# A change to a kernel

A Trainium2 kernel in Tile. Each change is traced through the code before it is run; then its result is given, and at the end why.

## The inputs

From the reference program:

~~~python
D_MODEL = 1024
BATCH = 1
SEQ = 512
DEPTH = 1
GRID_W = 64
CTX_LEN = 256
NORM_EPS = 1e-6
N_MOD = 6
DN_HEADS = 8
DN_HEAD_DIM = 128
DN_WIDTH = DN_HEADS * DN_HEAD_DIM
DN_CHUNK = 64
DN_CONV = 4
HY_WIDTH = 1024
HY_CONV = 3
HY_EMB = 33
HY_BANDS = (HY_EMB - 1) // 2
HY_FILTER_HIDDEN = 64
HY_FAST_DECAY_PCT = 0.3
HY_SLOW_DECAY_PCT = 1.5
HY_DECAY_TARGET = 1e-2
LRU_WIDTH = 1024
LRU_BLOCKS = 8
LRU_BLOCK = LRU_WIDTH // LRU_BLOCKS
LRU_CONV = 4
LRU_C = 8.0
FFN_HIDDEN = 2816
FFN_CONV = 3
N_BRANCH = 3
IN_SIZES = (3 * DN_WIDTH, DN_WIDTH, 4 * DN_HEADS, 3 * HY_WIDTH, LRU_WIDTH, LRU_WIDTH, N_BRANCH * D_MODEL)
N_IN = 3 * DN_WIDTH + DN_WIDTH + 4 * DN_HEADS + 3 * HY_WIDTH + 2 * LRU_WIDTH + N_BRANCH * D_MODEL
kernel_name = 'hybrid_deltanet_hyena_rglru_diffusion_block'
~~~

The reference program's inputs, by name, type and shape:

~~~text
x: float32 [1, 512, 1024]
c: float32 [1, 1024]
ctx: float32 [1, 256, 1024]
c_ctx: float32 [1024]
w_mod: float32 [1, 1024, 6144]
b_mod: float32 [1, 6144]
norm1_g: float32 [1, 1024]
norm2_g: float32 [1, 1024]
w_in: float32 [1, 1024, 12320]
dn_conv_w: float32 [1, 4, 3072]
dn_a_log: float32 [1, 2, 8]
dn_dt_bias: float32 [1, 2, 8]
dn_norm_g: float32 [1, 128]
hy_conv_w: float32 [1, 3, 3072]
hy_conv_b: float32 [1, 3072]
hy_w1: float32 [1, 33, 64]
hy_b1: float32 [1, 64]
hy_f1: float32 [1, 64]
hy_w2: float32 [1, 64, 64]
hy_b2: float32 [1, 64]
hy_f2: float32 [1, 64]
hy_w3: float32 [1, 64, 2048]
hy_bias: float32 [1, 1024]
lru_conv_w: float32 [1, 4, 1024]
lru_conv_b: float32 [1, 1024]
lru_w_a: float32 [1, 2, 8, 128, 128]
lru_b_a: float32 [1, 2, 1024]
lru_w_x: float32 [1, 2, 8, 128, 128]
lru_b_x: float32 [1, 2, 1024]
lru_lambda: float32 [1, 2, 1024]
w_proj_dn: float32 [1, 1024, 1024]
w_proj_hy: float32 [1, 1024, 1024]
w_proj_lru: float32 [1, 1024, 1024]
w_out: float32 [1, 1024, 1024]
ffn_up: float32 [1, 1024, 5632]
ffn_conv_w: float32 [1, 3, 3, 5632]
ffn_down: float32 [1, 2816, 1024]
final_norm_g: float32 [1024]
~~~

## The kernel

This version passes the check below. Parts that the changes do not touch are left out, as marked.

~~~python
import math
from contextlib import ExitStack
import numpy as np
import concourse.bass as bass
import concourse.tile as tile
from concourse import mybir
from concourse._compat import with_exitstack
F32 = mybir.dt.float32
F32R = mybir.dt.float32r
AF = mybir.ActivationFunctionType
ALU = mybir.AluOpType
PSUM = bass.MemoryType.PSUM
DRAM = bass.MemoryType.DRAM
P = 128
D = 1024
NL = 512
NX = 256
NT = NX + NL
KD = D // P
EPS = 1e-6
FFN = 2816
NF = FFN // P
BLK_LX, BLK_LY, BLK_GL = 0, 8, 16
BLK_AB, BLK_Q, BLK_K, BLK_V = 24, 25, 33, 41
BLK_HX0, BLK_HX1, BLK_HV = 49, 57, 65
BLK_GH, BLK_Z, BLK_GD = 73, 81, 89
NBLK = 97
PCOLS = [
# ... lines 29 to 33 left out
POFF = {}
# ... lines 35 to 38 left out
NPC = _o
class Ring:
    def __init__(self, make, kb, offs):
        self.make, self.kb, self.offs, self.i = make, kb, offs, 0
    def __call__(self, shape, dt=F32):
        off = self.offs[self.i % len(self.offs)]
        self.i += 1
        return self.make(off, shape, dt, self.kb)
def seq(off, kb, n):
    return [off + kb * i for i in range(n)]
ARENA = 196
@with_exitstack
def tile_block(ctx: ExitStack, tc: tile.TileContext, I: dict, out: bass.AP, dbg=None, upto=99):
    nc = tc.nc
    sb = ctx.enter_context(tc.tile_pool(name="sb", bufs=1))
    pp = ctx.enter_context(tc.tile_pool(name="pp", bufs=1, space=PSUM))
    dr = ctx.enter_context(tc.tile_pool(name="dr", bufs=1, space=DRAM))
    base = (nc.sbuf_usable_end - ARENA * 1024) // 32 * 32
    regions = {}
    banks = [pp.tile([P, 512], F32, name=f"bank{i}") for i in range(8)]
    def shaped(ap, shape):
        shape = list(shape)
        if len(shape) == 2:
            return ap
        names = "abcde"[:len(shape) - 1]
        return ap.rearrange("p (%s) -> p %s" % (" ".join(names), " ".join(names)),
                            **{n: d for n, d in zip(names[1:], shape[2:])})
    def at(off, shape, dt=F32, kb=None):
        n = int(np.prod(shape[1:]))
        size = int(kb * 256) if kb else n
        assert n <= size and off * 256 + size <= ARENA * 256, (shape, off, kb)
        key = (off, size, dt)
        if key not in regions:
            regions[key] = nc.alloc_sbuf_tensor_at(f"region{len(regions)}", [P, size], dt, offset=base + int(off * 1024)).ap()
        return shaped(regions[key][0:shape[0], 0:n], shape)
    def ring(kb, offs):
        return Ring(at, kb, offs)
    class Banks:
        def __init__(self, ids):
            self.ids, self.i = ids, 0
        def __call__(self, shape=(P, 512)):
            b = banks[self.ids[self.i % len(self.ids)]]
            self.i += 1
            n = int(np.prod(shape[1:]))
            return shaped(b[0:shape[0], 0:n], shape)
    def c1(shape, name, dt=F32):
        return sb.tile(shape, dt, tag=name, bufs=1, name=name)
    def dump(name, ap):
        if dbg is not None and name in dbg:
            nc.sync.dma_start(dbg[name], ap)
    def dbgk(name, i, ap):
        if dbg is not None and name in dbg:
            nc.sync.dma_start(dbg[name][i], ap)
    act = nc.scalar.activation
    stt = nc.vector.scalar_tensor_tensor
    vtt = nc.vector.tensor_tensor
    gtt = nc.gpsimd.tensor_tensor
    mmul = nc.tensor.matmul
    load = nc.sync.dma_start
    pc = c1([P, NPC], "pc")
    load(pc, I["pc"])
    def pv(name):
        o, w = POFF[name]
        return pc[:, o:o + w]
    ones = c1([P, P], "ones")
    nc.gpsimd.memset(ones, 1.0)
    epsc = c1([P, 1], "epsc")
    nc.gpsimd.memset(epsc, EPS)
    nhalf = c1([P, 8], "nhalf")
    nc.gpsimd.memset(nhalf, -0.5)
    ident = c1([P, P], "ident")
    mask = c1([P, 2, 64], "mask")
    wr, wh, wl = ring(4, seq(0, 4, 3)), ring(4, seq(12, 4, 2)), ring(4, seq(20, 4, 2))
    HB = 28
    hh, hl = at(HB, [P, KD, NL], F32R), at(HB + 16, [P, KD, NL], F32R)
    def split(raw, hi, lo, e_hi="pool", e_lo="dve"):
        if e_hi == "act":
            act(hi, raw, AF.Copy)
        elif e_hi == "pool":
            nc.gpsimd.tensor_scalar(hi, raw, 1.0, 0.0, op0=ALU.mult, op1=ALU.add)
        else:
            nc.vector.tensor_copy(hi, raw)
        (vtt if e_lo == "dve" else gtt)(lo, raw, hi.bitcast(F32), op=ALU.subtract)
    def load_w(src, shape=(P, KD, P), e_hi="pool", e_lo="dve"):
        raw = wr(shape)
        load(raw, src)
        hi, lo = wh(shape, F32R), wl(shape, F32R)
        split(raw, hi, lo, e_hi, e_lo)
        return hi, lo
    def mm3(ps, lh, ll, rh, rl, start, stop):
        mmul(ps, lh, rh, start=start, stop=False)
        mmul(ps, lh, rl, start=False, stop=False)
        mmul(ps, ll, rh, start=False, stop=stop)
    def project(w, outs):
        whi, wlo = w
        for k in range(KD):
            for ps, rh, rl in outs:
                mm3(ps, whi[:, k, :], wlo[:, k, :], rh[:, k, :], rl[:, k, :], k == 0, k == KD - 1)
    def softplus(x, o, n, pre):
        e = c1([P, n], pre + "_e")
        s = c1([P, n], pre + "_s")
        q = c1([P, n], pre + "_q")
        act(e, x, AF.Abs)
        act(e, e, AF.Exp, scale=-1.0)
        nc.vector.tensor_scalar(s, e, 2.0, None, op0=ALU.add)
        nc.vector.reciprocal(s, s)
        vtt(s, s, e, op=ALU.mult)
        vtt(e, s, s, op=ALU.mult)
        nc.vector.tensor_scalar(q, e, 1.0 / 17.0, None, op0=ALU.mult)
        for k in range(7, 0, -1):
            stt(q, q, 1.0 / (2 * k + 1), e, op0=ALU.add, op1=ALU.mult)
        stt(q, q, 1.0, s, op0=ALU.add, op1=ALU.mult)
        nc.vector.tensor_scalar(e, x, 0.0, None, op0=ALU.max)
        stt(o, q, 2.0, e, op0=ALU.mult, op1=ALU.add)
    hc = at(60, [P, 2, KD, NX], F32R)
    hch, hcl = hc[:, 0], hc[:, 1]
    mm, dn = Banks([0, 1, 2]), Banks([3, 4, 5, 6, 7])
# ... lines 156 to 186 left out
    for blk in range(16):
# ... lines 188 to 195 left out
        vtt(xk[k], xk[k], rs, op=ALU.mult)
# ... lines 197 to 207 left out
    Hd = dr.tile([4, P, 4, 2, 256], F32, name="Hd")
    C1, C2, C3 = 6.28125, 0.0019350051879882812, 3.0199160050561733e-07
    def rsin(x):
        nc.vector.tensor_scalar(kk, x, 1.0 / (2 * math.pi), 12582912.0, op0=ALU.mult, op1=ALU.add)
        nc.vector.tensor_scalar(kk, kk, -12582912.0, None, op0=ALU.add)
        for cst in (C1, C2, C3):
            stt(x, kk, -cst, x, op0=ALU.mult, op1=ALU.add)
        nc.vector.tensor_scalar(x, x, 3.1415925, -3.1415925, op0=ALU.min, op1=ALU.max)
        act(x, x, AF.Sin)
    for layer in range(2):
        ps = dn([64, 512])
# ... lines 219 to 223 left out
    gtt(w3s, w3[0], w3[1], op=ALU.add)
    gtt(w3d, w3[0], w3[1], op=ALU.subtract)
# ... lines 226 to 261 left out
    mm, dn = Banks([0, 1, 2, 3]), Banks([4, 5, 6, 7])
# ... lines 263 to 266 left out
    ur = ring(2, seq(186, 2, 4))
# ... lines 268 to 275 left out
    lcb = pv("lru_conv_b")
    def conv4(o, parts, w, b=None):
        for ps, off, n in parts:
            if b is None:
                act(o[:, off:off + n], ps, AF.Copy, scale=w[:, 1:2])
            else:
                act(o[:, off:off + n], ps, AF.Identity, scale=w[:, 1:2], bias=b)
            stt(o[:, off + 1:off + n], ps[:, 0:n - 1], w[:, 0:1], o[:, off + 1:off + n], op0=ALU.mult, op1=ALU.add)
            stt(o[:, off:off + n - 1], ps[:, 1:n], w[:, 2:3], o[:, off:off + n - 1], op0=ALU.mult, op1=ALU.add)
            stt(o[:, off:off + n - 2], ps[:, 2:n], w[:, 3:4], o[:, off:off + n - 2], op0=ALU.mult, op1=ALU.add)
    GC = math.sqrt(2.0 / math.pi)
    mgd = dr.tile([8, P, NL], F32, name="mgd")
    gated = dr.tile([4, 8, P, NL], F32, name="gated")
    def lru_in(g):
        w = load_w(I["w_in"][BLK_LX + g])
        pl, px = mm(), mm([P, NX])
        project(w, [(pl, hh, hl), (px, hch, hcl)])
        xs, xsh, xsl = xsr([P, NT]), xshr([P, NT], F32R), xslr([P, NT], F32R)
        conv4(xs, [(px, 0, NX), (pl, NX, NL)], lcw[:, g, :], lcb[:, g:g + 1])
        split(xs, xsh, xsl, "act", "dve")
        return xs, xsh, xsl
    def lru_scan(g, xs, xsh, xsl):
# ... lines 298 to 313 left out
        gtt(II, II, xs.unsqueeze(1).to_broadcast([P, 2, NT]), op=ALU.mult)
# ... lines 315 to 327 left out
        act(RR, RR, AF.Sqrt)
        gtt(II, II, RR, op=ALU.mult)
        scan = nc.vector.tensor_tensor_scan
        scan(A2[:, 0], AA[:, 0], II[:, 0], 0.0, op0=ALU.mult, op1=ALU.add)
        rv = lambda x, lo, hi: x[:, 1, lo:hi][:, ::-1]
        scan(rv(A2, 0, NX), rv(AA, 0, NX), rv(II, 0, NX), 0.0, op0=ALU.mult, op1=ALU.add)
        scan(rv(A2, NX, NT), rv(AA, NX, NT), rv(II, NX, NT), A2[:, 1, 0:1], op0=ALU.mult, op1=ALU.add)
        return A2
    def lru_out(g, A2):
        w = load_w(I["w_in"][BLK_LY + g])
        py = mm()
        project(w, [(py, hh, hl)])
        y, u = yr_([P, NL]), yr_([P, NL])
        act(y, py, AF.Copy)
        act(u, py, AF.Square)
        nc.gpsimd.tensor_scalar(u, u, 0.044715, 1.0, op0=ALU.mult, op1=ALU.add)
        gtt(u, u, y, op=ALU.mult)
        act(u, u, AF.Tanh, scale=GC)
        stt(y, u, 1.0, y, op0=ALU.add, op1=ALU.mult)
        gtt(u, A2[:, 0, NX:], A2[:, 1, NX:], op=ALU.add)
        stt(y, u, 0.5, y, op0=ALU.mult, op1=ALU.mult)
        split(y, olh[:, g, :], oll[:, g, :], "act", "dve")
        dbgk("o_lru", g, y)
    def gate(z_, m):
        blk, func = ((BLK_Z, AF.Silu), (BLK_GD, AF.Sigmoid), (BLK_GH, AF.Sigmoid), (BLK_GL, AF.Sigmoid))[z_]
        w = load_w(I["w_in"][blk + m])
        pg = mm()
        project(w, [(pg, hh, hl)])
        th = ur([P, NL])
        act(th, pg, func)
        load(gated[z_, m], th)
    def branch_out(br, m, th, oh, ol):
        w = load_w(I["w_proj"][br, m])
        po = mm()
        project(w, [(po, oh, ol)])
        vtt(th, th, po, op=ALU.mult)
    nxt = lru_in(0)
    for g in range(8):
# ... lines 366 to 368 left out
        A2 = lru_scan(g, *cur)
        gate(3, g)
        lru_out(g, A2)
    def lru_merge(m):
        th = ur([P, NL])
        load(th, gated[3, m])
        branch_out(2, m, th, olh, oll)
        load(mgd[m], th)
    if upto <= 1:
        for m in range(8):
            lru_merge(m)
        dump("mg", mgd)
        return
    NH, TT = 8, 6
    KQ = [at(108 + 16 * i, [P, 4, 8, 2, 64]) for i in range(2)]
    ksr, knr, kdr = ring(3, seq(140, 3, 2)), ring(3, seq(146, 3, 2)), ring(3, seq(152, 3, 2))
    qsr = ring(2, seq(158, 2, 4))
    dbr = ring(2, seq(166, 2, 4))
    cstB = at(174, [P, 8, P])
    load(cstB, I["c_tok"])
    w = load_w(I["w_in"][BLK_AB])
    pl, px = mm(), mm([P, NX])
    project(w, [(pl, hh, hl), (px, hch, hcl)])
    abr = at(178, [32, NT])
    act(abr[:, 0:NX], px[0:32, :], AF.Copy)
    act(abr[:, NX:], pl[0:32, :], AF.Copy)
    abp = dn([P, TT, 32])
    for i in range(TT):
        nc.tensor.transpose(abp[:, i, :], abr[:, i * P:(i + 1) * P], ident[0:32, 0:32])
    abv = abp.rearrange("p t (d k h) -> p d k t h", d=2, k=2)
    xa, beta, ga, gc, fc = (c1([P, 2, TT, NH], n) for n in ("xa", "beta", "ga", "gc", "fc"))
    for d in range(2):
        vtt(xa[:, d], abv[:, d, 0], pv("dt_bias")[:, d * 8:d * 8 + 8].unsqueeze(1).to_broadcast([P, TT, NH]), op=ALU.add)
        act(beta[:, d], abv[:, d, 1], AF.Sigmoid)
    fl = lambda x: x.rearrange("p d t h -> p (d t h)")
    softplus(fl(xa), fl(ga), 96, "spa")
    nea = c1([P, 16], "nea")
    act(nea, pv("a_log"), AF.Exp)
    nc.vector.tensor_scalar(nea, nea, -1.0, None, op0=ALU.mult)
    for d in range(2):
        vtt(ga[:, d], ga[:, d], nea[:, d * 8:d * 8 + 8].unsqueeze(1).to_broadcast([P, TT, NH]), op=ALU.mult)
    gcp = dn([P, 2, TT, NH])
    for d in range(2):
        mmul(gcp[:, d], cstB[:, d, :], ga[:, d], start=True, stop=True)
    act(gc, gcp, AF.Copy)
    glp = dn([P, 2, TT, NH])
    egp = dn([P, 2, 2, TT, NH])
    for d in range(2):
        mmul(glp[:, d], cstB[:, 2 + d, :], gc[:, d], start=True, stop=True)
        for c in range(2):
            mmul(egp[:, d, c], cstB[:, 4 + d * 2 + c, :], gc[:, d], start=True, stop=True)
    egl = c1([P, 2, 2, TT, NH], "egl")
    act(egl, egp, AF.Exp)
    vtt(fc, glp, gc, op=ALU.subtract)
    act(fc, fc, AF.Exp)
    vtt(fc, fc, beta, op=ALU.mult)
    rsrc = at(181, [P, TT, 2, 2, NH])
    for d in range(2):
        nc.vector.tensor_copy(rsrc[:, :, 0, d, :], gc[:, d])
        act(rsrc[:, :, 1, d, :], gc[:, d], AF.Exp)
    rows = at(182, [32, NT])
    for lo, n in ((0, 4), (4, 2)):
        rp = dn([32, n, P])
        for i in range(n):
            nc.tensor.transpose(rp[:, i, :], rsrc[:, lo + i].rearrange("p k d h -> p (k d h)"), ident)
        act(rows[:, lo * P:(lo + n) * P], rp.rearrange("p n q -> p (n q)"), AF.Copy)
    rowd = dr.tile([2, 2, 12, NH, 64], F32, name="rowd")
    for k in range(2):
        for d in range(2):
            load(rowd[k, d].rearrange("c h i -> h c i"),
                 rows[k * 16 + d * 8:k * 16 + d * 8 + 8, :].rearrange("h (c i) -> h c i", i=64))
    dcw = pv("dn_conv_w").rearrange("p (b j) -> p b j", j=4)
    kdd = dr.tile([2, TT, P, NH, P], F32, name="kdd")
    vd = dr.tile([TT, P, NH, P], F32, name="vd")
    wad = dr.tile([2, TT, P, 2, 512], F32, name="wad")
    qss = c1([P, 4, NH], "qss")
    for h in range(NH):
        w = load_w(I["w_in"][BLK_Q + h])
        pl = mm()
        project(w, [(pl, hh, hl)])
        qs = qsr([P, NL])
        conv4(qs, [(pl, 0, NL)], dcw[:, h, :])
        kqv = KQ[h // 4][:, h % 4]
        act(kqv[:, :, 1, :], qs.rearrange("p (c i) -> p c i", i=64), AF.Silu)
        sq = qsr([P, 4, 2, 64])
        act(sq, kqv.rearrange("p (t c) k i -> p t c k i", c=2)[:, :, ::-1, 1, :], AF.Square)
        qp = dn([P, 4])
        for i in range(4):
            mmul(qp[:, i:i + 1], sq[:, i].rearrange("p c i -> p (c i)"), ones[:, 0:1], start=True, stop=True)
        nc.vector.tensor_copy(qss[:, :, h], qp)
        lru_merge(h)
    KTc = [at(76 + 4 * i, [P, 4, NX]) for i in range(2)]
    M1 = at(84, [P, 2, 4, NH, 64])
    M2 = [at(100 + 4 * d, [P, 2, NH, 64]) for d in range(2)]
    for h in range(NH):
        w = load_w(I["w_in"][BLK_K + h])
        pl, px = mm(), mm([P, NX])
        project(w, [(pl, hh, hl), (px, hch, hcl)])
        ks = ksr([P, NT])
        conv4(ks, [(px, 0, NX), (pl, NX, NL)], dcw[:, 8 + h, :])
        act(ks, ks, AF.Silu)
        kss = sb.tile([P, TT], F32, tag="kss", bufs=3, name=f"kss{h}")
        kn = knr([P, TT, P])
        tps = []
        for lo, n in ((0, 2), (2, 4)):
            tp = dn([P, n, P])
            for i in range(n):
                nc.tensor.transpose(tp[:, i, :], ks[:, (lo + i) * P:(lo + i + 1) * P], ident)
                junk = qsr([P, P])
                act(junk, tp[:, i, :], AF.Square, accum_out=kss[:, lo + i:lo + i + 1])
            tps.append((lo, n, tp))
        nc.vector.tensor_scalar(kss, kss, 1e-6, None, op0=ALU.add)
        gtt(kss, kss, nhalf[:, 0:TT], op=ALU.pow)
        for lo, n, tp in tps:
            vtt(kn[:, lo:lo + n, :], tp, kss[:, lo:lo + n].unsqueeze(2).to_broadcast([P, n, P]), op=ALU.mult)
        for d in range(2):
            kd = kdr([P, TT, P])
            gtt(kd, kn, fc[:, d, :, h].unsqueeze(2).to_broadcast([P, TT, P]), op=ALU.mult)
            load(kdd[d, :, :, h, :].rearrange("t p e -> p t e"), kd)
        for lo, n in ((0, 2), (2, 4)):
            tp = dn([P, n, P])
            for i in range(n):
                nc.tensor.transpose(tp[:, i, :], kn[:, lo + i, :], ident)
            if lo == 0:
                act(KTc[h // 4][:, h % 4, :], tp.rearrange("p n q -> p (n q)"), AF.Copy)
            else:
                act(KQ[h // 4][:, h % 4, :, 0, :], tp.rearrange("p n (c i) -> p (n c) i", i=64), AF.Copy)
    first = {0: [0, 1, 2, 3], 1: [0, 1, 4, 5]}
    second = {0: [4, 5], 1: [2, 3]}
    def mslot(d, i):
        if i in first[d]:
            return M1[:, d, first[d].index(i)]
        return M2[d][:, second[d].index(i)]
    def gram(i):
        if i < 2:
            gp = dn([P, NH, 64])
            for h in range(NH):
                for c in range(2):
                    kt = KTc[h // 4][:, h % 4, (i * 2 + c) * 64:(i * 2 + c + 1) * 64]
                    mmul(gp[c * 64:c * 64 + 64, h, :], kt, kt, start=True, stop=True)
            gps = [(0, 8, gp, None)]
        else:
            gps = []
            for hf in range(2):
                gp = dn([P, 4, 2, 64])
                for h in range(4):
                    for c in range(2):
                        kq = KQ[hf][:, h, (i - 2) * 2 + c]
                        mmul(gp[c * 64:c * 64 + 64, h], kq[:, 0, :], kq, start=True, stop=True)
                gps.append((hf * 4, 4, gp[:, :, 0, :], gp[:, :, 1, :]))
        for d in range(2):
            db = dbr([P, NH, 64])
            for c in range(2):
                load(db[c * 64:c * 64 + 64], rowd[0, d, i * 2 + c].partition_broadcast(64))
            vtt(db, db, gc[:, d, i, :].unsqueeze(2).to_broadcast([P, NH, 64]), op=ALU.subtract)
            vtt(db, db, mask[:, d, :].unsqueeze(1).to_broadcast([P, NH, 64]), op=ALU.min)
            act(db, db, AF.Exp)
            gtt(db, db, beta[:, d, i, :].unsqueeze(2).to_broadcast([P, NH, 64]), op=ALU.mult)
            ms = mslot(d, i)
            if i >= 2:
                at_ = dbr([P, NH, 64])
            for lo, n, g_, a_ in gps:
                vtt(ms[:, lo:lo + n, :], g_, db[:, lo:lo + n, :], op=ALU.mult)
                if a_ is not None:
                    vtt(at_[:, lo:lo + n, :], a_, db[:, lo:lo + n, :], op=ALU.mult)
            if i >= 2:
                load(wad[d, i, :, 1, :], at_.rearrange("p h i -> p (h i)"))
    for i in range(TT):
        gram(i)
    vtr = nc.vector.transpose
    NX_ = [[at(174 + 8 * d, [P, 32, 32]), at(178 + 8 * d, [P, 32, 32])] for d in range(2)]
    tmr = [ring(1, seq(190 + 2 * d, 1, 2)) for d in range(2)]
    def solve(d, tiles, M, dup, eng):
        n = len(tiles)
        N, X = NX_[d]
        tt_ = vtt if eng == "dve" else gtt
        for qd in range(4):
            b = qd % 2
            rows_ = slice(qd * 32, qd * 32 + 32)
            src = M[rows_].rearrange("p t h i -> p (t h) i")[:, :, b * 32:b * 32 + 32].rearrange("p a i -> p i a")
            if dup:
                src = src.unsqueeze(2).to_broadcast([32, 32, 2, 16])
            dst = N[rows_] if d == 0 else N[rows_].rearrange("p j i -> p i j")
            vtr(dst, src)
        nc.gpsimd.memset(X, 0.0)
        nc.gpsimd.memset(X.rearrange("p a b -> p (a b)")[:, ::33], 1.0)
        for j in range(31):
            r = 31 - j
            tmp = tmr[d]([P, r, j + 1])
            tt_(tmp, N[:, j + 1:, j].unsqueeze(2).to_broadcast([P, r, j + 1]),
                X[:, j, 0:j + 1].unsqueeze(1).to_broadcast([P, r, j + 1]), op=ALU.mult)
            tt_(X[:, j + 1:, 0:j + 1], X[:, j + 1:, 0:j + 1], tmp, op=ALU.subtract)
        Wu = N
        for qd in range(4):
            b = qd % 2
            rows_ = slice(qd * 32, qd * 32 + 32)
            xi = X[rows_] if d == 0 else X[rows_].rearrange("p j i -> p i j")
            dst = M[rows_].rearrange("p t h i -> p (t h) i")[:, :, b * 32:b * 32 + 32].rearrange("p a i -> p i a")
            if dup:
                tmp = junkr([P, 32, 32])
                vtr(tmp[rows_].rearrange("p a i -> p i a"), xi)
                nc.vector.tensor_copy(dst, tmp[rows_, 0:16, :].rearrange("p a i -> p i a"))
            else:
                vtr(dst, xi)
            if b == d:
                vtr(Wu[rows_].rearrange("p a j -> p j a"), xi.rearrange("p i j -> p j i"))
        Mv = M.rearrange("p t h i -> p (t h) i")
        Z = X.rearrange("p a b -> p (a b)")
        for half in range(n // 2):
            zp = dn([P, 16, 32])
            rp = dn([P, 16, 32])
            for c in range(2):
                pj = slice(c * 64 + d * 32, c * 64 + d * 32 + 32)
                pi = slice(c * 64 + (1 - d) * 32, c * 64 + (1 - d) * 32 + 32)
                ci = slice((1 - d) * 32, (1 - d) * 32 + 32)
                for a in range(16):
                    e = half * 16 + a
                    mmul(zp[pi, a, :], Mv[pj, e, ci], Wu[pj, e, :], start=True, stop=True)
                act(Z[pi, half * 512:half * 512 + 512], zp[pi].rearrange("p a b -> p (a b)"), AF.Copy)
                for a in range(16):
                    e = half * 16 + a
                    mmul(rp[pj, a, :], Z[pi, e * 32:e * 32 + 32], Mv[pi, e, ci], start=True, stop=True)
                act(Mv[pj, half * 16:half * 16 + 16, ci], rp[pj], AF.Copy, scale=-1.0)
        for a, i in enumerate(tiles):
            load(wad[d, i, :, 0, :], M[:, a].rearrange("p h i -> p (h i)"))
    def value(h):
        w = load_w(I["w_in"][BLK_V + h])
        pl, px = mm(), mm([P, NX])
        project(w, [(pl, hh, hl), (px, hch, hcl)])
        vs = ksr([P, NT])
        conv4(vs, [(px, 0, NX), (pl, NX, NL)], dcw[:, 16 + h, :])
        act(vs, vs, AF.Silu)
        vt = knr([P, TT, P])
        for lo, n in ((0, 2), (2, 4)):
            tp = dn([P, n, P])
            for i in range(n):
                nc.tensor.transpose(tp[:, i, :], vs[:, (lo + i) * P:(lo + i + 1) * P], ident)
            act(vt[:, lo:lo + n, :], tp, AF.Copy)
        load(vd[:, :, h, :].rearrange("t p e -> p t e"), vt)
    junkr = ring(4, seq(158, 4, 2))
    solve(0, first[0], M1[:, 0], False, "dve")
    solve(1, first[1], M1[:, 1], False, "pool")
    for h in range(4):
        value(h)
    solve(0, second[0], M2[0], True, "dve")
    solve(1, second[1], M2[1], True, "pool")
    for h in range(4, 8):
        value(h)
    for nm, x_ in (("kdd", kdd), ("vd", vd), ("rowd", rowd)):
        dump(nm, x_)
    dump("egl", egl)
    if dbg is not None and "wad" in dbg:
        for d in range(2):
            load(dbg["wad"][d, :, :, 0, :], wad[d, :, :, 0, :])
            load(dbg["wad"][d, 2:, :, 1, :], wad[d, 2:, :, 1, :])
    dump("qss", qss)
    dump("KQ", KQ[0])
    if upto <= 2:
        return
    ur = ring(2, [186, 188])
    mm, dn = Banks([0, 1]), Banks([2, 3, 4, 5, 6, 7])
    o = at(60, [P, 4, NH, P])
    S = [at(84 + 4 * d, [P, NH, P]) for d in range(2)]
    war = ring(4, seq(92, 4, 4))
    kdr, vr = ring(4, seq(140, 4, 3)), ring(4, seq(152, 4, 3))
    wqr = ring(4, seq(164, 4, 3))
    egr = ring(2, seq(176, 2, 2))
    rvr = ring(2, seq(180, 2, 3) + [194])
    zer = c1([32, 64], "zer")
    nc.gpsimd.memset(zer, 0.0)
    order = {0: list(range(12)), 1: [3, 2, 1, 0] + list(range(11, 3, -1))}
    tl = {}
    def tile_loads(d, i):
        v, kd = vr([P, NH, P]), kdr([P, NH, P])
        load(v, vd[i])
        load(kd, kdd[d, i])
        n = 1 if i < 2 else 2
        wa = war([P, n, NH, 64])
        load(wa.rearrange("p n h i -> p n (h i)"), wad[d, i, :, 0:n, :])
        return v, kd, wa
    def step(s, d):
        ch = order[d][s]
        i, c = ch // 2, ch % 2
        if i not in tl.get(d, {}):
            tl[d] = {i: tile_loads(d, i)}
        v, kd, wa = tl[d][i]
        rc, rq = slice(c * 64, c * 64 + 64), slice((1 - c) * 64, (1 - c) * 64 + 64)
        lat = i >= 2
        if s:
            eg = egr([P, NH, 64])
            load(eg, rowd[1, d, ch].partition_broadcast(P))
            wq = wqr([P, NH, 2, 64] if lat else [P, NH, 64])
            for hf in range(2):
                hs = slice(hf * 4, hf * 4 + 4)
                if lat:
                    ov = wq[:, hs] if c == 0 else wq[:, hs, ::-1, :]
                    gtt(ov, KQ[hf][:, :, ch - 4], eg[:, hs].unsqueeze(2).to_broadcast([P, 4, 2, 64]), op=ALU.mult)
                else:
                    gtt(wq[:, hs], KTc[hf][:, :, ch * 64:ch * 64 + 64], eg[:, hs], op=ALU.mult)
        A, Bp, rr, vt = [None] * 2, [None] * 2, [None] * 2, [None] * 2
        for hf in range(2):
            hs = slice(hf * 4, hf * 4 + 4)
            if s:
                A[hf] = dn([P, 4, P])
                for h in range(4):
                    hd = hf * 4 + h
                    if lat:
                        mmul(A[hf][:, h, :], wq[:, hd].rearrange("p a i -> p (a i)"), S[d][:, hd, :],
                             start=(h == 0), stop=False)
                    else:
                        mmul(A[hf][rc, h, :], wq[:, hd], S[d][:, hd, :], start=True, stop=True)
                if lat:
                    mmul(A[hf][rc, 0, 0:2], zer, zer[:, 0:2], start=False, stop=True)
                rr[hf] = rvr([P, 4, P])
                vtt(rr[hf][rc], v[rc, hs, :], A[hf][rc], op=ALU.subtract)
                gtt(S[d][:, hs], S[d][:, hs], egl[:, d, c, i, hs].unsqueeze(2).to_broadcast([P, 4, P]), op=ALU.mult)
        for hf in range(2):
            Bp[hf] = dn([P, 4, P])
            for h in range(4):
                rhs = rr[hf][rc, h, :] if s else v[rc, hf * 4 + h, :]
                mmul(Bp[hf][rc, h, :], wa[rc, 0, hf * 4 + h, :], rhs, start=True, stop=True)
            vt[hf] = rvr([P, 4, P])
            act(vt[hf][rc], Bp[hf][rc], AF.Copy)
        for hf in range(2):
            hs = slice(hf * 4, hf * 4 + 4)
            if s < 11:
                p3 = dn([P, 4, P])
                for h in range(4):
                    mmul(p3[:, h, :], kd[rc, hf * 4 + h, :], vt[hf][rc, h, :], start=True, stop=True)
                if s:
                    vtt(S[d][:, hs], S[d][:, hs], p3, op=ALU.add)
                else:
                    act(S[d][:, hs], p3, AF.Copy)
            if lat:
                for h in range(4):
                    mmul(A[hf][rq, h, :], wa[rc, 1, hf * 4 + h, :], vt[hf][rc, h, :], start=False, stop=(h == 3))
                if (ch - 4 < 4) == (d == 0):
                    act(o[rq, i - 2, hs, :], A[hf][rq], AF.Copy)
                else:
                    vtt(o[rq, i - 2, hs, :], o[rq, i - 2, hs, :], A[hf][rq], op=ALU.add)
    modr = dr.tile([2, D], F32, name="modr")
    mod34 = c1([P, 2, 8], "mod34")
    def mod_chunk(q):
        acc = at(190, [P, D])
        for k in range(KD):
            w_ = wr([P, D])
            load(w_, I["w_mod2"][k * P:(k + 1) * P, q * D:(q + 1) * D])
            if k == 0:
                nc.vector.tensor_scalar(acc, w_, cc[:, k, 0:1], None, op0=ALU.mult)
            else:
                stt(acc, w_, cc[:, k, 0:1], acc, op0=ALU.mult, op1=ALU.add)
        if q in (1, 2):
            mp = mm([P, 8])
            for b in range(8):
                mmul(mp[:, b:b + 1], acc[:, b * P:(b + 1) * P], ones[:, 0:1], start=True, stop=True)
            vtt(mod34[:, q - 1], mp, pv("b_mod")[:, 16 + q * 8:24 + q * 8], op=ALU.add)
        else:
            row, brow = wr([1, D]), wr([1, D])
            load(brow, I["b_mod"][:, (2 + q) * D:(3 + q) * D])
            for b in range(2):
                mp = mm([1, 512])
                mmul(mp, ones[:, 0:1], acc[:, b * 512:(b + 1) * 512], start=True, stop=True)
                vtt(row[:, b * 512:(b + 1) * 512], mp, brow[:, b * 512:(b + 1) * 512], op=ALU.add)
            load(modr[0 if q == 0 else 1].unsqueeze(0), row)
    fill = [(z_, m) for z_ in range(3) for m in range(8)]
    for s_ in range(12):
        for d in range(2):
            step(s_, d)
        for z_, m in fill[2 * s_:2 * s_ + 2]:
            gate(z_, m)
        if s_ % 3 == 2:
            mod_chunk(s_ // 3)
    dump("o", o)
    if upto <= 3:
        return
    mm, dn = Banks([0, 1, 2]), Banks([3, 4, 5, 6, 7])
    fb, ib = at(76, [P, 2, 4, 2, 256], F32R), at(92, [P, 2, 4, 2, 256], F32R)
    odh, odl = at(108, [P, KD, NL], F32R), at(124, [P, KD, NL], F32R)
    ur = ring(2, seq(186, 2, 5))
    jkr = ring(0.5, seq(184, 0.5, 4))
    hcw = pv("hy_conv_w").rearrange("p (b j) -> p b j", j=3)
    hcb = pv("hy_conv_b")
    nc.gpsimd.dma_start(fb, I["c_fwd"])
    nc.gpsimd.dma_start(ib, I["c_inv"])
    ohh, ohl = at(108, [P, KD, NL], F32R), at(124, [P, KD, NL], F32R)
    ztr, Hqr = ring(8, [140]), ring(8, [156])
    x0r, zzr = ring(4, [148, 60]), ring(4, [152, 64])
    t2 = ring(2, seq(164, 2, 8))
    pqh_r, pql_r = ring(2, [164, 166, 180, 182]), ring(2, [174, 178, 72, 74])
    def conv3(o_, ps, blk):
        w = hcw[:, blk, :]
        n = NL
        act(o_, ps, AF.Identity, scale=w[:, 1:2], bias=hcb[:, blk:blk + 1])
        stt(o_[:, 1:n], ps[:, 0:n - 1], w[:, 0:1], o_[:, 1:n], op0=ALU.mult, op1=ALU.add)
        stt(o_[:, 0:n - 1], ps[:, 1:n], w[:, 2:3], o_[:, 0:n - 1], op0=ALU.mult, op1=ALU.add)
# ... lines 764 to 785 left out
    def hy_fft(qr, zth, ztl, x0s, zzs, Hq):
# ... lines 787 to 805 left out
        Y = []
        for z_ in range(2):
# ... lines 808 to 820 left out
        for a_, b_, op in ((yr, yr2, ALU.add), (yi, yi2, ALU.subtract), (yr, yr2, ALU.subtract), (yi, yi2, ALU.add)):
# ... lines 822 to 862 left out
    def dn_merge(m):
        th, mg_ = ur([P, NL]), ur([P, NL])
        load(th, gated[1, m])
        load(mg_, mgd[m])
        branch_out(0, m, th, odh, odl)
        gtt(th, th, mg_, op=ALU.add)
        load(mgd[m], th)
# ... lines 870 to 876 left out
    for qr in range(4):
        zth, ztl, x0s, zzs, Hq = hin
        Y = hy_fft(qr, *hin)
# ... lines 880 to 882 left out
    mm, acc4 = Banks([0, 1, 2, 3]), [banks[4 + i] for i in range(4)]
# ... lines 884 to 892 left out
    rs2, rs3 = c1([P, 4], "rs2"), c1([P, 4], "rs3")
    def down(src, k2, nk, half, lh, ll, e_hi="pool", e_lo="dve"):
        whi, wlo = load_w(src[half, k2], (P, 2, 512), e_hi, e_lo)
        for i in range(4):
            tk = slice(i * P, i * P + P)
            for kk_ in range(2):
                k = k2 * 2 + kk_
                mm3(acc4[i], lh(k)[:, tk], ll(k)[:, tk], whi[:, kk_], wlo[:, kk_], k == 0, k == nk - 1)
    def residual(half, row, ss, tmpr_):
        cs_ = slice(half * 512, half * 512 + 512)
        for i in range(4):
            tmp = tmpr_([P, 512])
            vtt(tmp, acc4[i], row[:, cs_], op=ALU.mult)
            vtt(x2[:, i, cs_], x2[:, i, cs_], tmp, op=ALU.add)
            act(tmp, x2[:, i, cs_], AF.Square, accum_out=ss[:, i, half:half + 1])
    def rstd(dst, ss, i):
        vtt(dst[:, i:i + 1], ss[:, i, 0:1], ss[:, i, 1:2], op=ALU.add)
        nc.vector.tensor_scalar(dst[:, i:i + 1], dst[:, i:i + 1], 1.0 / D, EPS, op0=ALU.mult, op1=ALU.add)
        gtt(dst[:, i:i + 1], dst[:, i:i + 1], nhalf[:, 0:1], op=ALU.pow)
# ... lines 912 to 916 left out
        gtt(th, th, mg_, op=ALU.add)
# ... lines 918 to 921 left out
    for k2 in range(4):
        down(I["w_out"], k2, KD, 1, lambda k: mgh[:, k], lambda k: mgl[:, k])
    residual(1, m2, ss2, ur)
    dump("x2", x2)
    if upto <= 5:
        return
    sc2 = c1([P, 8], "sc2")
    stt(sc2, mod34[:, 1], 1.0, pv("norm2_g"), op0=ALU.add, op1=ALU.mult)
    xn = [at(156 + 4 * i, [P, D]) for i in range(4)]
    for i in range(4):
        rstd(rs2, ss2, i)
        nc.vector.tensor_scalar(xn[i], x2[:, i], rs2[:, i:i + 1], None, op0=ALU.mult)
    h2h, h2l = at(108, [P, KD, NL], F32R), at(124, [P, KD, NL], F32R)
    ur = ring(2, seq(180, 2, 8))
    for k0 in range(0, KD, 4):
        tps = [shaped(banks[k0 // 4 * 4 + j if k0 == 0 else 4 + j], (P, 4, P)) for j in range(4)]
        for i in range(4):
            for j in range(4):
                nc.tensor.transpose(tps[j][:, i, :], xn[i][:, (k0 + j) * P:(k0 + j + 1) * P], ident)
        for j in range(4):
            k = k0 + j
            u_ = ur([P, NL])
            act(u_, tps[j].rearrange("p a b -> p (a b)"), AF.Identity, scale=sc2[:, k:k + 1], bias=mod34[:, 0, k:k + 1])
            split(u_, h2h[:, k], h2l[:, k], "act" if j % 2 else "pool", "dve")
    fcw = pv("ffn_conv_w").rearrange("p (b j) -> p b j", j=9)
    offs = seq(60, 2, 8) + seq(92, 2, 8) + seq(76, 2, 8) + seq(140, 2, 20)
    ah = [at(offs[2 * i], [P, NL], F32R) for i in range(NF)]
    al = [at(offs[2 * i + 1], [P, NL], F32R) for i in range(NF)]
    def conv33(u, ps, blk):
        w = fcw[:, blk, :]
        act(u, ps, AF.Copy, scale=w[:, 4:5])
        uv, pv_ = u.rearrange("p (r c) -> p r c", c=64), ps.rearrange("p (r c) -> p r c", c=64)
        for a in range(3):
            for b in range(3):
                if a == 1 and b == 1:
                    continue
                dy, dx = a - 1, b - 1
                ro = slice(max(0, -dy), 8 - max(0, dy))
                ri = slice(max(0, dy), 8 + min(0, dy))
                co = slice(max(0, -dx), 64 - max(0, dx))
                ci = slice(max(0, dx), 64 + min(0, dx))
                stt(uv[:, ro, co], pv_[:, ri, ci], w[:, a * 3 + b:a * 3 + b + 1], uv[:, ro, co], op0=ALU.mult, op1=ALU.add)
    for f in range(NF):
        uu = []
        for v_ in range(2):
            w = load_w(I["ffn_up"][v_ * NF + f], e_hi="act", e_lo="pool" if v_ else "dve")
            ps = mm()
            project(w, [(ps, h2h, h2l)])
            u_ = ur([P, NL])
            conv33(u_, ps, v_ * NF + f)
            uu.append(u_)
        act(uu[0], uu[0], AF.Silu)
        gtt(uu[0], uu[0], uu[1], op=ALU.mult)
        split(uu[0], ah[f], al[f], "act", "dve")
        if f % 2:
            down(I["ffn_down"], f // 2, NF, 0, lambda k: ah[k], lambda k: al[k], "act", "pool")
    residual(0, m5, ss3, ur)
    for k2 in range(NF // 2):
        down(I["ffn_down"], k2, NF, 1, lambda k: ah[k], lambda k: al[k])
    residual(1, m5, ss3, ur)
    for i in range(4):
        rstd(rs3, ss3, i)
        stt(x2[:, i], x2[:, i], rs3[:, i:i + 1], fg, op0=ALU.mult, op1=ALU.mult)
        load(out[0, i * P:(i + 1) * P, :], x2[:, i])
def _chan(a):
    a = np.asarray(a)
    c = a.shape[-1]
    lead = a.shape[:-1]
    a = a.reshape(lead + (c // P, P))
    n = len(lead)
    return np.ascontiguousarray(a.transpose((n + 1, n) + tuple(range(n)))).reshape(P, -1)
def _cols(w, lo, n):
    k = w.shape[0]
    return w[:, lo:lo + n * P].reshape(k // P, P, n, P).transpose(2, 1, 0, 3)
def _hyena_constants():
    f32 = np.float32
    n = NL
    perm = np.concatenate([np.arange(0, n, 2), np.arange(1, n, 2)])
    tt = np.linspace(0.0, 1.0, n, dtype=f32)
    omega = (f32(2.0 * math.pi) * np.arange(n, dtype=f32) / f32(n)).astype(f32)
    bands = np.linspace(1e-4, 15, 16, dtype=f32)
    arg = (bands[None, :] * omega[:, None]).astype(f32).astype(np.float64)
# ... lines 1004 to 1007 left out
    A = {"c_z": z[perm].T.astype(f32),
# ... lines 1009 to 1014 left out
    def hilo(x):
        x = x.astype(f32)
        b = x.view(np.uint32).astype(np.uint64)
        hi = ((b + 0x7FF + ((b >> 12) & 1)) & 0xFFFFF000).astype(np.uint32).view(f32)
        return np.stack([hi, x - hi])
# ... lines 1020 to 1023 left out
def _arrays(inp):
    f = {k: np.asarray(v) for k, v in inp.items()}
    A = {}
# ... lines 1027 to 1057 left out
    half = lambda w: w.reshape(w.shape[0] // (2 * P), 2, P, 2, 512).transpose(3, 0, 2, 1, 4)
# ... lines 1059 to 1075 left out
def kernel(**inputs):
# ... lines 1077 to 1080 left out
    for name, a in _arrays(inputs).items():
        arrays[f"in_{name}_dram"] = a
        aps[name] = nc.dram_tensor(f"in_{name}_dram", a.shape, mybir.dt.from_np(a.dtype), kind="ExternalInput").ap()
    out = nc.dram_tensor("out_0_dram", (1, NL, D), F32, kind="ExternalOutput").ap()
# ... lines 1085 to 1089 left out
~~~

## The check

Each version is built for the chip and then run in the instruction-level simulator with its race detector on. The run must end, and the outputs must be finite and agree with the reference within bounds. A version can fail by a data race, a semaphore race, a deadlock, NaN or inf, wrong values, a read of memory that it has not written, or a refusal by the build. The simulator fills memory that was never written with NaN and refuses most reads of bytes that still belong to an earlier tile. Tile gives a tile its slot at its first write; tiles of one tag take their slots in the order in which the code first writes them, while other ready work may be reordered; a deadlock over slots is found when the kernel is built.

## Change 1, to the kernel above

~~~diff
--- before.py
+++ after.py
@@ -121,9 +121,10 @@
         (vtt if e_lo == "dve" else gtt)(lo, raw, hi.bitcast(F32), op=ALU.subtract)
     def load_w(src, shape=(P, KD, P), e_hi="pool", e_lo="dve"):
         raw = wr(shape)
-        load(raw, src)
         hi, lo = wh(shape, F32R), wl(shape, F32R)
-        split(raw, hi, lo, e_hi, e_lo)
+        with tc.high_priority():
+            load(raw, src)
+            split(raw, hi, lo, e_hi, e_lo)
         return hi, lo
     def mm3(ps, lh, ll, rh, rl, start, stop):
         mmul(ps, lh, rh, start=start, stop=False)
@@ -348,9 +349,9 @@
         stt(y, u, 0.5, y, op0=ALU.mult, op1=ALU.mult)
         split(y, olh[:, g, :], oll[:, g, :], "act", "dve")
         dbgk("o_lru", g, y)
-    def gate(z_, m):
+    def gate(z_, m, e_hi="pool"):
         blk, func = ((BLK_Z, AF.Silu), (BLK_GD, AF.Sigmoid), (BLK_GH, AF.Sigmoid), (BLK_GL, AF.Sigmoid))[z_]
-        w = load_w(I["w_in"][blk + m])
+        w = load_w(I["w_in"][blk + m], e_hi=e_hi)
         pg = mm()
         project(w, [(pg, hh, hl)])
         th = ur([P, NL])
@@ -383,7 +384,8 @@
     KQ = [at(108 + 16 * i, [P, 4, 8, 2, 64]) for i in range(2)]
     ksr, knr, kdr = ring(3, seq(140, 3, 2)), ring(3, seq(146, 3, 2)), ring(3, seq(152, 3, 2))
     qsr = ring(2, seq(158, 2, 4))
-    dbr = ring(2, seq(166, 2, 4))
+    dbr = ring(1, seq(166, 1, 8))
+    NFILL = 10
     cstB = at(174, [P, 8, P])
     load(cstB, I["c_tok"])
     w = load_w(I["w_in"][BLK_AB])
@@ -396,7 +398,7 @@
     for i in range(TT):
         nc.tensor.transpose(abp[:, i, :], abr[:, i * P:(i + 1) * P], ident[0:32, 0:32])
     abv = abp.rearrange("p t (d k h) -> p d k t h", d=2, k=2)
-    xa, beta, ga, gc, fc = (c1([P, 2, TT, NH], n) for n in ("xa", "beta", "ga", "gc", "fc"))
+    xa, beta, ga, gc, ngc, fc = (c1([P, 2, TT, NH], n) for n in ("xa", "beta", "ga", "gc", "ngc", "fc"))
     for d in range(2):
         vtt(xa[:, d], abv[:, d, 0], pv("dt_bias")[:, d * 8:d * 8 + 8].unsqueeze(1).to_broadcast([P, TT, NH]), op=ALU.add)
         act(beta[:, d], abv[:, d, 1], AF.Sigmoid)
@@ -411,6 +413,7 @@
     for d in range(2):
         mmul(gcp[:, d], cstB[:, d, :], ga[:, d], start=True, stop=True)
     act(gc, gcp, AF.Copy)
+    act(ngc, gcp, AF.Copy, scale=-1.0)
     glp = dn([P, 2, TT, NH])
     egp = dn([P, 2, 2, TT, NH])
     for d in range(2):
@@ -458,9 +461,10 @@
         nc.vector.tensor_copy(qss[:, :, h], qp)
         lru_merge(h)
     KTc = [at(76 + 4 * i, [P, 4, NX]) for i in range(2)]
-    M1 = at(84, [P, 2, 4, NH, 64])
-    M2 = [at(100 + 4 * d, [P, 2, NH, 64]) for d in range(2)]
-    for h in range(NH):
+    M1 = [at(84 + 8 * d, [P, 4, NH, 64]) for d in range(2)]
+    M3 = at(100, [P, 2, 2, NH, 64])
+    first, second = {0: [0, 1, 2, 3], 1: [0, 1, 4, 5]}, {0: [4, 5], 1: [2, 3]}
+    def key(h):
         w = load_w(I["w_in"][BLK_K + h])
         pl, px = mm(), mm([P, NX])
         project(w, [(pl, hh, hl), (px, hch, hcl)])
@@ -493,106 +497,99 @@
                 act(KTc[h // 4][:, h % 4, :], tp.rearrange("p n q -> p (n q)"), AF.Copy)
             else:
                 act(KQ[h // 4][:, h % 4, :, 0, :], tp.rearrange("p n (c i) -> p (n c) i", i=64), AF.Copy)
-    first = {0: [0, 1, 2, 3], 1: [0, 1, 4, 5]}
-    second = {0: [4, 5], 1: [2, 3]}
-    def mslot(d, i):
-        if i in first[d]:
-            return M1[:, d, first[d].index(i)]
-        return M2[d][:, second[d].index(i)]
-    def gram(i):
-        if i < 2:
-            gp = dn([P, NH, 64])
-            for h in range(NH):
+    def gram(i, hf):
+        lat, hs = i >= 2, slice(hf * 4, hf * 4 + 4)
+        gp = dn([P, 4, 2, 64] if lat else [P, 4, 64])
+        for h in range(4):
+            for c in range(2):
+                rc = slice(c * 64, c * 64 + 64)
+                if lat:
+                    kq = KQ[hf][:, h, (i - 2) * 2 + c]
+                    mmul(gp[rc, h], kq[:, 0, :], kq, start=True, stop=True)
+                else:
+                    kt = KTc[hf][:, h, (i * 2 + c) * 64:(i * 2 + c + 1) * 64]
+                    mmul(gp[rc, h, :], kt, kt, start=True, stop=True)
+        g_ = gp[:, :, 0, :] if lat else gp
+        for d in range(2):
+            db = dbr([P, 4, 64])
+            for c in range(2):
+                load(db[c * 64:c * 64 + 64], rowd[0, d, i * 2 + c, hs].partition_broadcast(64))
+            gtt(db, db, mask[:, d, :].unsqueeze(1).to_broadcast([P, 4, 64]), op=ALU.add)
+            for h in range(4):
+                hd = hf * 4 + h
+                act(db[:, h, :], db[:, h, :], AF.Exp, bias=ngc[:, d, i, hd:hd + 1])
+            gtt(db, db, beta[:, d, i, hs].unsqueeze(2).to_broadcast([P, 4, 64]), op=ALU.mult)
+            if i in first[d]:
+                vtt(M1[d][:, first[d].index(i), hs, :], g_, db, op=ALU.mult)
+            else:
                 for c in range(2):
-                    kt = KTc[h // 4][:, h % 4, (i * 2 + c) * 64:(i * 2 + c + 1) * 64]
-                    mmul(gp[c * 64:c * 64 + 64, h, :], kt, kt, start=True, stop=True)
-            gps = [(0, 8, gp, None)]
-        else:
-            gps = []
-            for hf in range(2):
-                gp = dn([P, 4, 2, 64])
-                for h in range(4):
-                    for c in range(2):
-                        kq = KQ[hf][:, h, (i - 2) * 2 + c]
-                        mmul(gp[c * 64:c * 64 + 64, h], kq[:, 0, :], kq, start=True, stop=True)
-                gps.append((hf * 4, 4, gp[:, :, 0, :], gp[:, :, 1, :]))
-        for d in range(2):
-            db = dbr([P, NH, 64])
-            for c in range(2):
-                load(db[c * 64:c * 64 + 64], rowd[0, d, i * 2 + c].partition_broadcast(64))
-            vtt(db, db, gc[:, d, i, :].unsqueeze(2).to_broadcast([P, NH, 64]), op=ALU.subtract)
-            vtt(db, db, mask[:, d, :].unsqueeze(1).to_broadcast([P, NH, 64]), op=ALU.min)
-            act(db, db, AF.Exp)
-            gtt(db, db, beta[:, d, i, :].unsqueeze(2).to_broadcast([P, NH, 64]), op=ALU.mult)
-            ms = mslot(d, i)
-            if i >= 2:
-                at_ = dbr([P, NH, 64])
-            for lo, n, g_, a_ in gps:
-                vtt(ms[:, lo:lo + n, :], g_, db[:, lo:lo + n, :], op=ALU.mult)
-                if a_ is not None:
-                    vtt(at_[:, lo:lo + n, :], a_, db[:, lo:lo + n, :], op=ALU.mult)
-            if i >= 2:
-                load(wad[d, i, :, 1, :], at_.rearrange("p h i -> p (h i)"))
-    for i in range(TT):
-        gram(i)
+                    rc = slice(c * 64, c * 64 + 64)
+                    vtt(M3[d * 64:d * 64 + 64, second[d].index(i), c, hs, :], g_[rc], db[rc], op=ALU.mult)
+            if lat:
+                at_ = dbr([P, 4, 64])
+                vtt(at_, gp[:, :, 1, :], db, op=ALU.mult)
+                load(wad[d, i, :, 1, hf * 256:hf * 256 + 256], at_.rearrange("p h i -> p (h i)"))
     vtr = nc.vector.transpose
-    NX_ = [[at(174 + 8 * d, [P, 32, 32]), at(178 + 8 * d, [P, 32, 32])] for d in range(2)]
-    tmr = [ring(1, seq(190 + 2 * d, 1, 2)) for d in range(2)]
-    def solve(d, tiles, M, dup, eng):
-        n = len(tiles)
-        N, X = NX_[d]
+    def solve(dirs, M, NX_, tmr, eng):
+        N, X = NX_
         tt_ = vtt if eng == "dve" else gtt
         for qd in range(4):
-            b = qd % 2
+            b, d = qd % 2, dirs[qd // 2]
             rows_ = slice(qd * 32, qd * 32 + 32)
-            src = M[rows_].rearrange("p t h i -> p (t h) i")[:, :, b * 32:b * 32 + 32].rearrange("p a i -> p i a")
-            if dup:
-                src = src.unsqueeze(2).to_broadcast([32, 32, 2, 16])
-            dst = N[rows_] if d == 0 else N[rows_].rearrange("p j i -> p i j")
-            vtr(dst, src)
+            vtr(N[rows_] if d == 0 else N[rows_].rearrange("p j i -> p i j"),
+                M[rows_, :, b * 32:b * 32 + 32].rearrange("p a i -> p i a"))
         nc.gpsimd.memset(X, 0.0)
         nc.gpsimd.memset(X.rearrange("p a b -> p (a b)")[:, ::33], 1.0)
+        yield
         for j in range(31):
             r = 31 - j
-            tmp = tmr[d]([P, r, j + 1])
+            tmp = tmr([P, r, j + 1])
             tt_(tmp, N[:, j + 1:, j].unsqueeze(2).to_broadcast([P, r, j + 1]),
                 X[:, j, 0:j + 1].unsqueeze(1).to_broadcast([P, r, j + 1]), op=ALU.mult)
             tt_(X[:, j + 1:, 0:j + 1], X[:, j + 1:, 0:j + 1], tmp, op=ALU.subtract)
+            yield
         Wu = N
         for qd in range(4):
-            b = qd % 2
+            b, d = qd % 2, dirs[qd // 2]
             rows_ = slice(qd * 32, qd * 32 + 32)
             xi = X[rows_] if d == 0 else X[rows_].rearrange("p j i -> p i j")
-            dst = M[rows_].rearrange("p t h i -> p (t h) i")[:, :, b * 32:b * 32 + 32].rearrange("p a i -> p i a")
-            if dup:
-                tmp = junkr([P, 32, 32])
-                vtr(tmp[rows_].rearrange("p a i -> p i a"), xi)
-                nc.vector.tensor_copy(dst, tmp[rows_, 0:16, :].rearrange("p a i -> p i a"))
-            else:
-                vtr(dst, xi)
+            vtr(M[rows_, :, b * 32:b * 32 + 32].rearrange("p a i -> p i a"), xi)
             if b == d:
                 vtr(Wu[rows_].rearrange("p a j -> p j a"), xi.rearrange("p i j -> p j i"))
-        Mv = M.rearrange("p t h i -> p (t h) i")
+        yield
         Z = X.rearrange("p a b -> p (a b)")
-        for half in range(n // 2):
+        for half in range(2):
             zp = dn([P, 16, 32])
             rp = dn([P, 16, 32])
             for c in range(2):
+                d = dirs[c]
                 pj = slice(c * 64 + d * 32, c * 64 + d * 32 + 32)
                 pi = slice(c * 64 + (1 - d) * 32, c * 64 + (1 - d) * 32 + 32)
                 ci = slice((1 - d) * 32, (1 - d) * 32 + 32)
                 for a in range(16):
                     e = half * 16 + a
-                    mmul(zp[pi, a, :], Mv[pj, e, ci], Wu[pj, e, :], start=True, stop=True)
+                    mmul(zp[pi, a, :], M[pj, e, ci], Wu[pj, e, :], start=True, stop=True)
                 act(Z[pi, half * 512:half * 512 + 512], zp[pi].rearrange("p a b -> p (a b)"), AF.Copy)
                 for a in range(16):
                     e = half * 16 + a
-                    mmul(rp[pj, a, :], Z[pi, e * 32:e * 32 + 32], Mv[pi, e, ci], start=True, stop=True)
-                act(Mv[pj, half * 16:half * 16 + 16, ci], rp[pj], AF.Copy, scale=-1.0)
-        for a, i in enumerate(tiles):
-            load(wad[d, i, :, 0, :], M[:, a].rearrange("p h i -> p (h i)"))
+                    mmul(rp[pj, a, :], Z[pi, e * 32:e * 32 + 32], M[pi, e, ci], start=True, stop=True)
+                act(M[pj, half * 16:half * 16 + 16, ci], rp[pj], AF.Copy, scale=-1.0)
+            yield
+    def solve_first(d):
+        yield from solve((d, d), M1[d].rearrange("p t h i -> p (t h) i"),
+                         [at(174 + 8 * d + 4 * i, [P, 32, 32]) for i in range(2)], ring(1, seq(190 + 2 * d, 1, 2)),
+                         ("dve", "pool")[d])
+        for a, i in enumerate(first[d]):
+            load(wad[d, i, :, 0, :], M1[d][:, a].rearrange("p h i -> p (h i)"))
+    def solve_second():
+        yield from solve((0, 1), M3.rearrange("p t c h i -> p (t c h) i"),
+                         [at(158 + 4 * i, [P, 32, 32]) for i in range(2)], ring(1, seq(194, 1, 2)), "dve")
+        for d in range(2):
+            for t, i in enumerate(second[d]):
+                load(wad[d, i, :, 0, :].rearrange("(c j) x -> j c x", c=2),
+                     M3[d * 64:d * 64 + 64, t].rearrange("p c h i -> p c (h i)"))
     def value(h):
-        w = load_w(I["w_in"][BLK_V + h])
+        w = load_w(I["w_in"][BLK_V + h], e_hi="act")
         pl, px = mm(), mm([P, NX])
         project(w, [(pl, hh, hl), (px, hch, hcl)])
         vs = ksr([P, NT])
@@ -605,15 +602,28 @@
                 nc.tensor.transpose(tp[:, i, :], vs[:, (lo + i) * P:(lo + i + 1) * P], ident)
             act(vt[:, lo:lo + n, :], tp, AF.Copy)
         load(vd[:, :, h, :].rearrange("t p e -> p t e"), vt)
-    junkr = ring(4, seq(158, 4, 2))
-    solve(0, first[0], M1[:, 0], False, "dve")
-    solve(1, first[1], M1[:, 1], False, "pool")
-    for h in range(4):
-        value(h)
-    solve(0, second[0], M2[0], True, "dve")
-    solve(1, second[1], M2[1], True, "pool")
-    for h in range(4, 8):
-        value(h)
+    for h in range(NH):
+        key(h)
+        if h >= 4:
+            for i in [(0, 1), (2,), (3, 4), (5,)][h - 4]:
+                gram(i, 0)
+    for i in (0, 1, 2, 3, 4, 5):
+        gram(i, 1)
+    def run(gens, each):
+        gens, each, n = list(gens), list(each), 0
+        while gens or each:
+            for g_ in list(gens):
+                try:
+                    next(g_)
+                except StopIteration:
+                    gens.remove(g_)
+            n += 1
+            if each and (not gens or n % EVERY == 0):
+                each.pop(0)()
+    fill = [(z_, m) for z_ in range(3) for m in range(8)]
+    EVERY = 2
+    run([solve_first(1), solve_first(0), solve_second()],
+        [lambda h=h: value(h) for h in range(8)] + [lambda f=f: gate(*f, "act") for f in fill[:NFILL]])
     for nm, x_ in (("kdd", kdd), ("vd", vd), ("rowd", rowd)):
         dump(nm, x_)
     dump("egl", egl)
@@ -730,11 +740,11 @@
                 mmul(mp, ones[:, 0:1], acc[:, b * 512:(b + 1) * 512], start=True, stop=True)
                 vtt(row[:, b * 512:(b + 1) * 512], mp, brow[:, b * 512:(b + 1) * 512], op=ALU.add)
             load(modr[0 if q == 0 else 1].unsqueeze(0), row)
-    fill = [(z_, m) for z_ in range(3) for m in range(8)]
+    rest = fill[NFILL:]
     for s_ in range(12):
         for d in range(2):
             step(s_, d)
-        for z_, m in fill[2 * s_:2 * s_ + 2]:
+        for z_, m in rest[s_ * len(rest) // 12:(s_ + 1) * len(rest) // 12]:
             gate(z_, m)
         if s_ % 3 == 2:
             mod_chunk(s_ // 3)
~~~

### Trace

1. Hunks in order.
- `load_w`: load and split go under `tc.high_priority()`; rings `wr`, `wh`, `wl` unchanged.
- `gate`: new `e_hi` argument passed to `load_w`.
- `dbr`: eight 1 KiB slots at 166..173 instead of four of 2 KiB; `NFILL = 10`.
- New tile `ngc`, written by `act(ngc, gcp, AF.Copy, scale=-1.0)`.
- `M1` becomes two regions at 84 and 92; `M3` at 100, 8 KiB; the key loop becomes `key(h)`.
- `gram(i, hf)`: four heads per call; decay is now add of `mask`, then Exp with bias `ngc`; writes `M1`, `M3`, `wad[..., 1, ...]`.
- `solve` becomes a generator with `dirs`; `solve_first` uses 174..189 and tmp 190..193; `solve_second` uses 158..165 and tmp 194, 195.
- `value` splits on "act".
- `run` interleaves three solves, eight `value` calls and ten `gate` calls.
- The step loop takes the remaining 14 gates.

2. The decay arithmetic. Old lines: `vtt(db, db, gc..., op=ALU.subtract)`, `vtt(db, db, mask..., op=ALU.min)`, then Exp. That is exp(min(g_row − g_p, mask)). New lines: `gtt(db, db, mask..., op=ALU.add)`, then Exp with bias −g_p, giving exp(g_row + mask − g_p). The two agree where mask is 0 on kept entries, the difference there is at most 0, and mask is very negative on dropped entries. A mask with a large positive value on kept entries would also work under `min` and would overflow under `add`. The lines that fill `mask` are left out, so this stays open. Rounding in g_row + mask touches only dropped entries. Legality: `db` and `mask` are SBUF, so GpSimd may read them. The bias `ngc[:, d, i, hd:hd + 1]` is a [128,1] SBUF pointer, written before any `gram`.

3. `gram` shapes and order. `gram(i, 0)` runs from h = 4 and reads `KQ[0]`, `KTc[0]`, written by `key(0..3)`, except for the q half of `KQ[0]`, which the query loop wrote before. `gram(i, 1)` follows `key(7)`. `gp` is [P,4,2,64] = 512 fp32, one bank; the context form is 256. Each matmul has start and stop set, with nothing accumulating. `db` is 256 fp32, exactly 1 KiB; a latent call takes four slots of eight. `M1` at 84.. is now written from h = 4 of the key loop, after every `lru_merge(h)` of the query loop. `wad[d, i, :, 1, hf*256:...]` holds heads 4hf..4hf+3, the `(h i)` layout that `tile_loads` reads.

4. Coverage of `M3`. d = 0 writes partitions 0..63 for i = 4, 5; d = 1 writes 64..127 for i = 2, 3; each for c in 0, 1 and both `hs`. All of [P,2,2,8,64] is written. For d = 0, c = 1 the inputs `g_[64:128]` (PSUM) and `db[64:128]` (SBUF) go to output partitions 0..63. Is the shift legal? The Trainium skill, "VectorE: DVE Perf Modes", says the back end compares the start partitions of the SBUF inputs, and its hold model lets the output start in its own quadrant. Here one input is SBUF, and both inputs start at 64. The skill does not say that a 64-partition shifted output is refused; a small build risk stays. The store `"(c j) x -> j c x"` puts row c·64+j of `wad[d, i]` from `M3[d*64+j, t, c]`, which inverts the write. `solve((0, 1), ...)` takes d = `dirs[qd // 2]` per partition half, and 32 matrices (t c h) give `range(2)` halves of 16.

5. Does `gate` inside `run` overlap a solve? `gate` does `th = ur([P, NL])`. At that point the last printed binding is `ur = ring(2, seq(186, 2, 4))`: offsets 186, 188, 190, 192, each 2 KiB. The rebinding `ring(2, [186, 188])` comes after `run`. `solve_first(1)` has N = `at(174 + 8 + 0)` = 182..185 and X = `at(186)` = 186..189. So ring slots 186 and 188 are the two halves of X of `solve_first(1)`: rows 0..15 and rows 16..31 of each matrix. Slots 190 and 192 are the tmp rings of d = 0 and d = 1. In the passing version no `ur` call fell between the solves; the eight `lru_merge` calls ended earlier.

6. Running `run` by hand. A solve yields 1 + 31 + 1 + 2 = 35 times. Round n = 1 does the transposes and `memset(X, ...)`; round n ≥ 2 does j = n − 2, up to j = 30 at n = 32. With `EVERY = 2`, values run at n = 2, 4, ..., 16. Gates run at n = 18, 20, ..., 36. At n = 18 the solve has finished j = 16; at n = 24, j = 22. Four consecutive `ur` calls visit all four slots, so among gates n = 18, 20, 22, 24 one writes 186 and one writes 188, whatever the ring's phase. Counting only the printed calls, 8 gates and 8 merges, the phase is 0: n = 18 writes 186, n = 20 writes 188.

7. What the overwrite does. `act(th, pg, func)` writes Silu values over 2 KiB of all 128 partitions. Slot 188 holds rows 16..31 of X. After n = 20, step j = 19 reads `X[:, 19, 0:20]` and updates `X[:, 20:, 0:20]`, all inside that slot. Slot 186 holds finished rows 0..15, read at n = 33 by `vtr(M[rows_, ...], xi)`. Both reads now see gate output. The inverse for d = 1, tiles 0, 1, 4, 5, goes to `wad[1, i, :, 0, :]` and into `step`. The overwrite is certain in program order.

8. Which class? The two accesses use different region keys, `(186, 512, F32)` and `(186, 1024, F32)`. The passing code reuses such overlaps in turn: `lru_merge` uses 186 as `th`, then X is memset over it, and `rsrc` at 181 precedes N at 182. It ran clean under the race detector, which points to ordering by address. The gate's write is then ordered after X's earlier accesses and before its later ones. The difference here is that X is read, not written, first after another tensor wrote those bytes. The simulator refuses most reads of bytes that belong to another tile; whether that applies to `alloc_sbuf_tensor_at` regions is not shown. If it does not, Silu values of modest size pass through at most 14 more substitution steps and a recurrence of 12 chunks in fp32. That is most likely finite and wrong, with overflow a lesser possibility.

9. Remaining places. Gate writes at 190 and 192 fall between rounds; each `tmp` is written and read inside one round, so they are harmless. `solve_second` at 158..165 takes over `qsr` after the last `key`; for `vs` and `vt`, `value` uses only `ksr` and `knr` (140..151). Its largest tmp is 16·16 = 256 fp32, fitting 1 KiB, and 195 + 1 = 196 meets `ARENA`. `zp`, `rp` are used up within a round. `rest` has 14 entries, and slices `s_*14//12` run from 0:1 to 12:14, covering all. `high_priority` reorders only ready work, and the rings are fixed addresses with no slots to wait on.

10. Weighing. The overwrite of X at 186..189 by `gate` is certain on every schedule, so the version should fail. The mask content and the shifted output are open but only possible. The first symptom is the read of X at j = 19, or at the latest n = 33, of bytes last written as `th`. That read of another tensor's data comes before any output comparison, so a refusal there is the forecast, with finite wrong values close behind.

Verdict before the run: it reads memory that it has not written, or goes out of bounds (chance of passing: 4 in 100).

### Result

The version read memory that it had not written, or went out of bounds.

~~~text
RuntimeError: Attempt to read data for sbuf tensor region101_3964 (id: 145) accessed memory that's potentially conflicting with
  - region64_1142 (line 72, id: 88)
~~~

## Trying a fix

Steps 5 to 7 found this. The message gives no offsets: the reader region101 is likely X of `solve_first(1)`, and region64, id 88, likely a `ur` slot at 186 or 188. Repair: `th` needs space idle throughout `run`; 166..173 is free after the last `gram`.

~~~diff
--- before.py
+++ after.py
@@ -623,4 +623,5 @@
     fill = [(z_, m) for z_ in range(3) for m in range(8)]
     EVERY = 2
+    ur = ring(2, seq(166, 2, 4))
     run([solve_first(1), solve_first(0), solve_second()],
         [lambda h=h: value(h) for h in range(8)] + [lambda f=f: gate(*f, "act") for f in fill[:NFILL]])
~~~

Four 2 KiB slots fill 166..173, between the second solve's 158..165 and N at 174. `dbr` ends before `run`, `vs` and `vt` of `value` stay in 140..151, and `ur` returns to 186 and 188 before the steps. The later `wqr` ring reuses 164..175 after the gates stored their tiles. No solve is touched. The remaining risks are the left-out mask values under add and the shifted 64-partition output into `M3`, whose values this run never compared. Chance of passing: 87 in 100.

The patched version passed the check.

The run confirms that the build accepts 166..173 for `th` and that the outputs agree with the reference, so the `mask` add and the shifted write into `M3` pass too. It tests no hunk alone, and the patched version was not run on a chip. The patch moves only the `th` tiles of the gates inside `run`. Its pass bears out that their slots over X were the fault, though the message gives no offsets. The `kdr` bytes at 152..157, idle after the last `key`, would serve as well.

## Why change 1 failed

Rule, from the check: most reads of SBUF bytes that another tensor wrote last are refused, and this holds for regions placed by fixed offset. In the original kernel the same addresses were safe because no `ur` call fell between X's `memset` and its last read.

A chip would be harmed: the code overwrites live X, which feeds `wad[1, i, :, 0, :]`.

The trace in hindsight. Steps 5 to 7 decided it; the addresses and the round counts hold.

Step 8 is false in "`rsrc` at 181 precedes N at 182" as an overlap: `rsrc` is 192 fp32, 768 bytes, and ends below 182; `rows` at 182 overlaps N.

Step 6's phase 0 rested on left-out lines having no `ur` call; its four-slot argument did not. Step 8's doubt is settled: the refusal applies to `alloc_sbuf_tensor_at` regions. Step 2 rested on the unprinted `mask` lines. The patched version keeps that add and step 4's shifted `M3` write unchanged and passed, so neither breaks the build or the outputs within the bounds; the contents of `mask` stay unprinted.

To carry over. When a change moves a helper call to run between the steps of another computation, find which binding of each fixed-address ring is in force at the new call site. Compare its offsets with every region still live there.
